# A change to a kernel

A Trainium2 kernel in Tile for eight cores. Each change is traced through the code before it is run; then its result is given, and at the end why.

## The inputs

From the reference program:

~~~python
D_MODEL = 1024
BATCH = 1
SEQ = 512
DEPTH = 1
DEC_BATCH = 1
DEC_SEQ = 1024
PAST_LEN = 128
HEAD_DIM = 128
A_Q_HEADS = 8
A_KV_HEADS = 2
A_HALF_WINDOW = 128
A_BLOCK = 128
B_GROUPS = ((128, 1), (512, 4), (2048, 16))
B_HEADS = 4
B_BLOCK = 64
D_FF = 4 * D_MODEL
ROPE_THETA = 10000.0
EPS = 1e-6
NEG = -1e30
A_Q = A_Q_HEADS * HEAD_DIM
A_KV = A_KV_HEADS * HEAD_DIM
B_W = B_HEADS * HEAD_DIM
N_B = len(B_GROUPS)
D_IN = A_Q + 2 * A_KV + 3 * N_B * B_W + 2 * D_MODEL
kernel_name = "hybrid_window_dilated_encoder"
_drawn_inputs = setup_float32
def setup_float32(seed: int = 0) -> dict:
    key = jax.random.key(0)
    ks = jax.random.split(key, 14)
    f32 = jnp.float32
    def nrm(k, shape, scale):
        return jax.random.normal(k, shape, f32) * scale
    return {
        "x_prompt": nrm(ks[0], (BATCH, SEQ, D_MODEL), 1.0),
        "x_sample": nrm(ks[1], (DEC_BATCH, DEC_SEQ, D_MODEL), 1.0),
        "w_in": nrm(ks[2], (DEPTH, D_MODEL, D_IN), D_MODEL ** -0.5),
        "sink": nrm(ks[3], (DEPTH, A_Q_HEADS), 0.5),
        "w_a": nrm(ks[4], (DEPTH, A_Q, D_MODEL), A_Q ** -0.5),
        "w_b": nrm(ks[5], (DEPTH, B_W, D_MODEL), B_W ** -0.5),
        "w_o": nrm(ks[6], (DEPTH, D_MODEL, D_MODEL), D_MODEL ** -0.5),
        "g_pre_mix": 1.0 + nrm(ks[7], (DEPTH, D_MODEL), 0.1),
        "g_post_mix": 1.0 + nrm(ks[8], (DEPTH, D_MODEL), 0.1),
        "g_pre_mlp": 1.0 + nrm(ks[9], (DEPTH, D_MODEL), 0.1),
        "g_post_mlp": 1.0 + nrm(ks[10], (DEPTH, D_MODEL), 0.1),
        "w_1": nrm(ks[11], (DEPTH, D_MODEL, D_FF), D_MODEL ** -0.5),
        "w_2": nrm(ks[12], (DEPTH, D_FF, D_MODEL), D_FF ** -0.5),
    }
def setup_float32(seed=0):
    import zlib
    import numpy as np
    out = dict(_drawn_inputs(seed))
    spreads = {}
    factors = {'sink': 8.0}
    for name, (base, spread) in spreads.items():
        noise = np.random.default_rng([zlib.crc32(name.encode()), seed]).standard_normal(out[name].shape)
        drawn = base * np.exp(spread * noise) if base else spread * noise
        out[name] = __import__('jax').numpy.asarray(drawn.astype(out[name].dtype))
    for name, factor in factors.items():
        out[name] = (out[name] * factor).astype(out[name].dtype)
    return out
def setup_inputs():
    return {k: jnp.asarray(v).astype(jnp.bfloat16) for k, v in setup_float32(0).items()}
~~~

## The kernel

This version passes the check below.

~~~python
from contextlib import ExitStack
import numpy as np
import ml_dtypes
import concourse.bass as bass
from concourse import mybir
BF = mybir.dt.bfloat16
F32 = mybir.dt.float32
ACT = mybir.ActivationFunctionType
ALU = mybir.AluOpType
AX = mybir.AxisListType
GROUPS = [list(range(8))]
EPS = 1e-6
NEG = -1e30
SQ = float(128.0 ** -0.5)
CORES = ("core_a", "core_b", "hbm")
def input_shard_spec():
    return {"x_prompt": (None, CORES, None), "x_sample": (None, CORES, None)}
def _bf(a):
    return np.ascontiguousarray(a.astype(ml_dtypes.bfloat16))
def _token_pos(r):
    a, b = np.arange(32), np.arange(64)
    return np.concatenate([64 * r + 2 * a, 64 * r + 2 * a + 1, 128 * r + 2 * b, 128 * r + 2 * b + 1])
def _tables():
    inv = np.power(10000.0, -np.arange(64, dtype=np.float32) / 64).astype(np.float32)
    t = np.zeros((8, 128, 2, 192), np.float32)
    for r in range(8):
        ang = inv[:, None] * _token_pos(r).astype(np.float32)[None, :]
        t[r, :64, 0] = t[r, 64:, 0] = np.cos(ang)
        t[r, :64, 1] = np.sin(ang)
        t[r, 64:, 1] = -np.sin(ang)
    return _bf(t)
NAT_S = np.concatenate([2 * np.arange(64), 2 * np.arange(64) + 1])
NAT_P = np.concatenate([64 * s + 2 * np.arange(32) + e for s in range(2) for e in range(2)])
MA, MB1, MB4, MB16, NM = (3, 0), (10, 6), 14, 17, 18
def _masks():
    m = np.zeros((2, 128, NM, 128), np.float32)
    def put(p, i, ok):
        m[p, :, i] = np.where(ok, 0.0, NEG)
    o = np.arange(128)
    for p in range(2):
        for seq, nat in ((0, NAT_P), (1, NAT_S)):
            for j in range(3):
                put(p, MA[seq] + j, np.abs(nat[None, :] + 128 * (j - 1) - nat[:, None]) <= 128)
            for j in range(4):
                put(p, MB1[seq] + j, np.abs(nat[None, :] + 128 * (j - 1) - (2 * o + p)[:, None]) <= 64)
        for j in range(3):
            d = o[None, :] + 128 * (j - 1) - o[:, None]
            put(p, MB4 + j, (np.abs(d) <= 128) & (d % 2 == 0))
        put(p, MB16, (o[None, :] - o[:, None]) % 8 == 0)
    return _bf(m)
def kernel(tc, ins, outs):
    nc = tc.nc
    rope_d = nc.inline_tensor(_tables(), name="c_rope")
    mask_d = nc.inline_tensor(_masks(), name="c_mask")
    id_d = nc.inline_tensor(_bf(np.eye(128)), name="c_id")
    pid = nc.partition_id()
    par = pid % 2
    whole = ExitStack()
    whole.enter_context(tc.manual_schedule(engines={mybir.EngineType.PE, mybir.EngineType.SP}))
    cp = whole.enter_context(tc.sbuf_pool(name="const", bufs=1))
    small = whole.enter_context(tc.sbuf_pool(name="small", bufs=6))
    wpool = whole.enter_context(tc.sbuf_pool(name="wpool", bufs=11))
    pp = whole.enter_context(tc.psum_pool(name="pp", bufs=2))
    phB = ExitStack()
    pb = phB.enter_context(tc.sbuf_pool(name="pb", bufs=1, side="right"))
    atp = phB.enter_context(tc.sbuf_pool(name="attn", bufs=3, side="right"))
    ph1 = ExitStack()
    p1 = ph1.enter_context(tc.sbuf_pool(name="p1", bufs=1))
    tmp = ph1.enter_context(tc.sbuf_pool(name="tmp", bufs=2))
    warm = small.tile([1, 1], F32, name="warm")
    nc.vector.memset(warm[:], 0.0)
    nc.scalar.activation(out=warm[:], in_=warm[:], func=ACT.Sqrt)
    NOWN = (64, 128)
    xo = [p1.tile([NOWN[k], 1024], BF, name=f"xo{k}") for k in range(2)]
    xv = [ins[nm][0].rearrange("(i two) d -> two i d", two=2) for nm in ("x_prompt", "x_sample")]
    def x_load(eng, k, e):
        h = NOWN[k] // 2
        eng.dma_start(out=xo[k][e * h:(e + 1) * h, :], in_=xv[k][e])
    x_load(nc.sync, 1, 0)
    x_load(nc.scalar, 1, 1)
    ident = cp.tile([128, 128], BF, name="ident")
    nc.sync.dma_start(out=ident[:], in_=id_d[:, :])
    grow = cp.tile([32, 128], BF, name="grow")
    gcols = cp.tile([128, 4, 8], F32, name="gcols")
    GAINS = ("g_pre_mix", "g_post_mix", "g_pre_mlp", "g_post_mlp")
    def g_load(eng, k):
        eng.dma_start(out=grow[8 * k:8 * k + 8, :], in_=ins[GAINS[k]][0].rearrange("(c p) -> c p", p=128))
    g_load(nc.scalar, 0)
    x_load(nc.sync, 0, 0)
    x_load(nc.sync, 0, 1)
    rope_t = cp.tile([128, 2, 192], BF, name="rope_t")
    queue = []
    SYNC = mybir.DependencyInfo(mybir.DependencyClass.Sync, mybir.DependencyReason.DATA)
    def load(out, in_):
        d = nc.sync.dma_start(out=out, in_=in_)
        if len(queue) >= 3:
            tc.add_manual_dep(d.ins, queue[-3], SYNC)
        queue.append(d.ins.name)
    def wunit(src, c, parts=2):
        t = wpool.tile([128, 4096], BF, name="wslot")
        v = t[:].rearrange("p (c n) -> p c n", c=c)
        n = v.shape[2] // parts
        for q in range(parts):
            load(v[:, :, q * n:(q + 1) * n], src[:, :, q * n:(q + 1) * n])
        return v
    w_in = ins["w_in"][0].rearrange("(c p) n -> p c n", p=128)
    win_unit = lambda col: wunit(w_in[:, :, col:col + 512], 8)
    wA = [win_unit(0)]
    nc.sync.dma_start(out=rope_t[:], in_=rope_d[bass.ds(pid, 1)].rearrange("o p k n -> (o p) k n"))
    wA += [win_unit(512 * k) for k in range(1, 3)]
    sinkb = cp.tile([128, 1], BF, name="sinkb")
    sinkf = cp.tile([128, 1], F32, name="sinkf")
    with nc.allow_non_contiguous_dma(reason="sink"):
        nc.sync.dma_start(out=sinkb[:], in_=ins["sink"][:, bass.ds(pid, 1)].to_broadcast([128, 1]))
    wB1 = [win_unit(3072 + 512 * k) for k in range(2)]
    for k in range(1, 4):
        g_load(nc.sync, k)
    mask = pb.tile([128, NM, 128], BF, name="mask")
    mask_src = mask_d[bass.ds(par, 1)].rearrange("o p j k -> (o p) j k")
    wB1.append(win_unit(3072 + 1024))
    load(mask[:, :6, :], mask_src[:, :6, :])
    eps1 = cp.tile([128, 1], F32, name="eps1")
    nc.vector.memset(eps1[:], 1024 * EPS)
    eps4 = cp.tile([128, 1], F32, name="eps4")
    nc.vector.memset(eps4[:], 4096 * EPS)
    ones = cp.tile([128, 128], BF, name="ones")
    nc.vector.memset(ones[:], 1.0)
    hTo = p1.tile([128, 8, 192], BF, name="hTo")
    hN = cp.tile([128, 8, 192], BF, name="hN")
    xTo = cp.tile([128, 8, 192], F32, name="xTo")
    rsn = cp.tile([128, 2], F32, name="rsn")
    rsd = cp.tile([128, 2], F32, name="rsd")
    rsT = cp.tile([128, 192], BF, name="rsT")
    ph0 = ExitStack()
    p0 = ph0.enter_context(tc.psum_pool(name="p0", bufs=4))
    def gains(lo, hi, pool, nm):
        pt = pool.tile([128, 4, 128], F32, name=nm)
        nc.tensor.matmul(pt[:, 0, :8 * (hi - lo)], lhsT=grow[:8 * hi] if lo == 0 else grow[:], rhs=ident[:8 * hi, 8 * lo:8 * hi], start=True, stop=True)
        nc.vector.tensor_scalar(out=gcols[:, lo:hi, :], in0=pt[:, 0, :8 * (hi - lo)].rearrange("p (k c) -> p k c", c=8),
                                scalar1=32.0, scalar2=None, op0=ALU.mult)
        if hi > 2:
            nc.vector.tensor_copy(gcols[:, 2, :], pt[:, 0, 8 * (2 - lo):8 * (3 - lo)])
    def transpose_in(k, q):
        n, o = NOWN[k], 64 * k
        pt = p0.tile([128, 4, 128], F32, name="p0")
        for kk in range(4):
            c = 4 * q + kk
            nc.tensor.matmul(pt[:, kk, :n], lhsT=xo[k][:, c * 128:(c + 1) * 128], rhs=ident[:n, :n], start=True, stop=True)
        nc.vector.tensor_tensor(out=hTo[:, 4 * q:4 * q + 4, o:o + n], in0=pt[:, :, :n],
                                in1=gcols[:, 0, 4 * q:4 * q + 4].unsqueeze(2).to_broadcast([128, 4, n]), op=ALU.mult)
        nc.scalar.copy(xTo[:, 4 * q:4 * q + 4, o:o + n], pt[:, :, :n])
    def norm_in(k):
        n = NOWN[k]
        ss = small.tile([128, 2], F32, name="ss")
        junk = tmp.tile([128, 1024], BF, name="junk", bufs=1)
        nc.scalar.activation(out=junk[:n], in_=xo[k][:], func=ACT.Square, accum_out=ss[:n, 0:1])
        nc.scalar.activation(out=ss[:n, 1:2], in_=ss[:n, 0:1], func=ACT.Sqrt, bias=eps1[:n])
        nc.vector.reciprocal(rsn[:n, k:k + 1], ss[:n, 1:2])
        nc.gpsimd.tensor_copy(rsd[:n, k:k + 1], rsn[:n, k:k + 1])
        if k == 0:
            nc.gpsimd.tensor_copy(rsd[64:128, 0:1], rsn[:64, 0:1])
        dg = small.tile([128, 128], BF, name="dg")
        nc.vector.tensor_scalar(out=dg[:n], in0=ident[:n], scalar1=rsn[:n, k:k + 1], scalar2=None, op0=ALU.mult)
        return dg
    gains(0, 1, p0, "p0")
    for q in range(2):
        transpose_in(1, q)
        transpose_in(0, q)
    dg = [norm_in(0), norm_in(1)]
    def norm_rows():
        pt = p0.tile([128, 512], F32, name="p0")
        for k in range(2):
            n, o = NOWN[k], 64 * k
            nc.tensor.matmul(pt[:, o:o + n], lhsT=ones[:n], rhs=dg[k][:n, :n], start=True, stop=True)
        nc.vector.tensor_tensor(out=rope_t[:], in0=rope_t[:], in1=pt[:, :192].unsqueeze(1).to_broadcast([128, 2, 192]), op=ALU.mult)
        nc.scalar.copy(rsT[:], pt[:, :192])
    cosb = lambda m: rope_t[:, 0:1, :].to_broadcast([128, m, 192])
    def qk_tiles(w, c0, m, scale, between=None):
        raw = tmp.tile([128, 4, 192], BF, name="raw")
        for e0 in range(0, m, 2):
            if e0:
                yield
            ps = pp.tile([128, 2, 256], F32, name="pp")
            for e in range(2):
                col = c0 + 128 * (e0 + e)
                for c in range(8):
                    nc.tensor.matmul(ps[:, e, :192], lhsT=w[:, c, col:col + 128], rhs=hTo[:, c, :], start=(c == 0), stop=(c == 7))
            if between and e0 == 2:
                between()
            nc.scalar.activation(out=raw[:, e0:e0 + 2, :], in_=ps[:, :, :192], func=ACT.Copy, scale=scale)
        t1 = tmp.tile([128, 4, 192], BF, name="t1")
        t2 = tmp.tile([128, 4, 192], BF, name="t2")
        nc.vector.tensor_tensor(out=t1[:, :m], in0=raw[:, :m], in1=cosb(m), op=ALU.mult)
        for a, b in ((0, 64), (64, 0)):
            nc.vector.tensor_tensor(out=t2[a:a + 64, :m], in0=raw[b:b + 64, :m],
                                    in1=rope_t[b:b + 64, 1:2, :].to_broadcast([64, m, 192]), op=ALU.mult)
        yield t1[:, :m], t2[:, :m]
    def whole_qk(*a, **kw):
        *_, t = qk_tiles(*a, **kw)
        return t
    def add(out, a, b):
        nc.vector.tensor_tensor(out=out, in0=a, in1=b, op=ALU.add)
    def put_all(sp, ss_, t, dup):
        m = 8 // dup
        for dst, lo, n in ((sp, 0, 64), (ss_, 64, 128)):
            a, b = (z[:, :, lo:lo + n] for z in t)
            if dup > 1:
                dst = dst.rearrange("p (m d) n -> p m d n", d=dup)
                for d in range(dup):
                    add(dst[:, :, d, :], a, b)
            else:
                add(dst, a, b)
    def put_parity(sp, ss_, t):
        for dst, lo, n in ((sp, 0, 32), (ss_, 64, 64)):
            a, b = (z[:, :, lo:lo + 2 * n].rearrange("p m (e n) -> p m e n", e=2) for z in t)
            add(dst.rearrange("p (m e) n -> p m e n", e=2), a, b)
    def v_tiles(w, c0, m, dup, vp, vs, ks=(0, 1), split=True):
        for k in ks:
            n, o, dst = NOWN[k], 64 * k, (vp, vs)[k]
            ps = pp.tile([128, 512], F32, name="pp")
            halves = [(0, m)] if k else [(0, m // 2), (m // 2, m)]
            for c in range(8):
                for h, (lo, hi) in enumerate(halves):
                    nc.tensor.matmul(ps[64 * h:64 * h + n, :(hi - lo) * 128], lhsT=hTo[:, c, o:o + n],
                                     rhs=w[:, c, c0 + lo * 128:c0 + hi * 128], start=(c == 0), stop=(c == 7))
            for h in range(2):
                ms = m // 2
                p0_, c0_ = (0, ms * 128 * h) if k else (64 * h, 0)
                dv = dst[:n, dup * ms * h:dup * ms * (h + 1)].rearrange("p (m d) n -> p m d n", d=dup)
                src = ps[p0_:p0_ + n, c0_:c0_ + ms * 128].rearrange("p (m n) -> p m n", n=128).unsqueeze(2).to_broadcast([n, ms, dup, 128])
                sc = rsd[p0_:p0_ + n, k:k + 1]
                if h and split:
                    nc.vector.tensor_scalar(out=dv, in0=src, scalar1=sc, scalar2=None, op0=ALU.mult)
                else:
                    nc.scalar.activation(out=dv, in_=src, func=ACT.Copy, scale=sc)
    def exchange(name, moves):
        with tc.collective(replica_groups=GROUPS, shared_outs=[d for d, _, _ in moves], sems=1, stream=name) as cc:
            (recv,) = cc.sems
            inc = 0
            for d, s, pat in moves:
                inc += cc.remote_dma_broadcast_einops(d, s, remote_sem=recv, rearrange=pat)
            cc.wait_inc(recv, inc, acquire=[d for d, _, _ in moves])
    PAT = "R p S f -> S p R f"
    PATD = "R p S f -> S R p f"
    def pair(pool, tag, kind, fp, fs):
        s = tmp.tile([128, 8 * 192], BF, name=f"send{kind}")
        sp = s[:, :8 * fp].rearrange("p (r n) -> p r n", r=8)
        ss_ = s[:, 8 * fp:8 * (fp + fs)].rearrange("p (r n) -> p r n", r=8)
        rp = pool.tile([128, 8, fp], BF, name=f"rp{tag}")
        rs_ = pool.tile([128, 8, fs], BF, name=f"rs{tag}")
        return sp, ss_, rp[:], rs_[:]
    def nat_bufs(pool, tag):
        vp = tmp.tile([64, 8, 128], BF, name="vp")
        vs = tmp.tile([128, 8, 128], BF, name="vs")
        rp = pool.tile([64, 8, 128], BF, name=f"rvp{tag}")
        v = pool.tile([128, 12, 128], BF, name=f"v{tag}")
        return vp, vs, rp, v
    def nat_moves(b):
        return [(b[2][:], b[0][:], PAT), (b[3][:, 4:12, :], b[1][:], PAT)]
    def nat_place(b):
        r = b[2][:].rearrange("p (t two) f -> two p t f", two=2)
        nc.gpsimd.tensor_copy(b[3][0:64, 0:4, :], r[0])
        nc.gpsimd.tensor_copy(b[3][64:128, 0:4, :], r[1])
        return b[3]
    def own_bufs(tag):
        vp = tmp.tile([64, 8, 128], BF, name="vp")
        vs = tmp.tile([128, 8, 128], BF, name="vs")
        dp = nc.dram_tensor(f"dvp{tag}", [8, 64, 128], BF)
        ds_ = nc.dram_tensor(f"dvs{tag}", [8, 128, 128], BF)
        return vp, vs, dp, ds_
    def own_moves(b):
        return [(b[2][:, :, :], b[0][:], PATD), (b[3][:, :, :], b[1][:], PATD)]
    def own_place(tag, b):
        v = pb.tile([128, 6, 128], BF, name=f"v{tag}")
        ds_ = b[3].rearrange("(t two) p f -> two p t f", two=2)
        dp = b[2].rearrange("(t four) p f -> four p t f", four=4)
        for k in range(2):
            nc.sync.dma_start(out=v[64 * k:64 * k + 64, 2:6, :], in_=ds_[k][bass.ds(par * 64, 64)])
        for k in range(4):
            nc.sync.dma_start(out=v[32 * k:32 * k + 32, 0:2, :], in_=dp[k][bass.ds(par * 32, 32)])
        return v
    qA, kA = pair(p1, "qA", "q", 64, 128), pair(p1, "kA", "k", 64, 128)
    for k in range(2):
        t = whole_qk(wA[k], 0, 4, SQ, between=(lambda: (norm_rows(), ph0.close())) if k == 0 else None)
        for dst, lo, n in ((qA[0], 0, 64), (qA[1], 64, 128)):
            add(dst[:, 4 * k:4 * k + 4, :], t[0][:, :, lo:lo + n], t[1][:, :, lo:lo + n])
    put_all(kA[0], kA[1], whole_qk(wA[2], 0, 2, 1.0), 4)
    bA = nat_bufs(p1, "A")
    v_tiles(wA[2], 256, 2, 4, bA[0], bA[1], split=False)
    def qk_moves(q, k):
        return [(q[2], q[0], PAT), (q[3], q[1], PAT), (k[2], k[0], PAT), (k[3], k[1], PAT)]
    exchange("A", qk_moves(qA, kA) + nat_moves(bA))
    nc.vector.tensor_copy(sinkf[:], sinkb[:])
    qB, kB, vB = {}, {}, {}
    def proj_B(g, ws):
        q = pair(pb, f"q{g}", "q", 32, 64)
        k = pair(pb, f"k{g}", "k", 64, 128) if g == 0 else pair(pb, f"k{g}", "k", 32, 64)
        b = nat_bufs(pb, "B0") if g == 0 else own_bufs(f"B{g}")
        gq = qk_tiles(ws[0], 0, 4, SQ)
        gk = qk_tiles(ws[1], 0, 4, 1.0)
        def q1():
            put_parity(q[0], q[1], next(gq))
        def k1():
            if g == 0:
                put_all(k[0], k[1], next(gk), 2)
            else:
                put_parity(k[0], k[1], next(gk))
        def v1():
            v_tiles(ws[2], 0, 4, 2, b[0], b[1], (1,))
            exchange(f"B{g}", qk_moves(q, k) + (nat_moves if g == 0 else own_moves)(b))
            qB[g], kB[g], vB[g] = q[2:], k[2:], b
        return [lambda: next(gq), q1, lambda: next(gk), k1, lambda: v_tiles(ws[2], 0, 4, 2, b[0], b[1], (0,)), v1]
    sB1 = proj_B(1, wB1)
    for f in sB1[:4]:
        f()
    nc.gpsimd.tensor_tensor(out=hN[:], in0=hTo[:], in1=rsT[:].unsqueeze(1).to_broadcast([128, 8, 192]), op=ALU.mult)
    gains(1, 4, pp, "pp")
    nat_place(bA)
    wB2 = [win_unit(1536 + 3072 + 512 * k) for k in range(3)]
    wB0 = [win_unit(1536 + 512 * k) for k in range(3)]
    load(mask[:, 6:, :], mask_src[:, 6:, :])
    psS = phB.enter_context(tc.psum_pool(name="psS", bufs=3))
    psT = phB.enter_context(tc.psum_pool(name="psT", bufs=2))
    psO = phB.enter_context(tc.psum_pool(name="psO", bufs=1))
    sendA = p1.tile([128, 8, 192], BF, name="sendA")
    recvA = cp.tile([128, 8, 192], BF, name="recvA")
    sendB = [pb.tile([128, 8, n], BF, name=f"sendB{n}") for n in (32, 64)]
    recvB = [cp.tile([128, 8, n], BF, name=f"recvB{n}") for n in (32, 64)]
    def att_s(runs, vt, sink, out_write):
        n = len(vt)
        nb = (n + 3) // 4
        S = [psS.tile([128, 512], F32, name="S") for _ in range(nb)]
        mx = small.tile([128, 8], F32, name="mx")
        nm = small.tile([128, 1], F32, name="nm")
        den = small.tile([128, 4], F32, name="den")
        P = atp.tile([128, 385 if n <= 3 else 1408], BF, name="P3" if n <= 3 else "P11", bufs=3 if n <= 3 else 2)
        wid = [min(512, n * 128 - 512 * b) for b in range(nb)]
        seg = 0
        for b in range(nb):
            todo = []
            for c0, m, mi, kap, qap in runs:
                lo, hi = max(c0, 4 * b), min(c0 + m, 4 * b + 4)
                if lo < hi:
                    cols = slice((lo - 4 * b) * 128, (hi - 4 * b) * 128)
                    nc.tensor.matmul(S[b][:, cols], lhsT=qap, rhs=kap[:, (lo - c0) * 128:(hi - c0) * 128], start=True, stop=True, skip_group_check=True)
                    mk = mask[:, mi:mi + 1, :].to_broadcast([128, hi - lo, 128]) if mi == MB16 else mask[:, mi + lo - c0:mi + hi - c0, :]
                    todo.append((S[b][:, cols].rearrange("p (j k) -> p j k", k=128), mk))
            for sv, mk in todo:
                nc.vector.tensor_tensor_reduce(out=sv, in0=sv, in1=mk, scale=1.0,
                                               scalar=sinkf[:, 0:1] if sink else -3e38, op0=ALU.add, op1=ALU.max, accum_out=mx[:, seg:seg + 1])
                seg += 1
        if sink:
            nc.vector.tensor_copy(S[0][:, wid[0]:wid[0] + 1], sinkf[:])
            wid[0] += 1
        nc.vector.tensor_reduce(out=nm[:], in_=mx[:, :seg], axis=AX.X, op=ALU.max, negate=True)
        for b in range(nb):
            nc.scalar.activation(out=P[:, 512 * b:512 * b + wid[b]], in_=S[b][:, :wid[b]], func=ACT.Exp, bias=nm[:, 0:1], accum_out=den[:, b:b + 1])
        nd = nb
        return dict(n=n, P=P, den=den, nd=nd, vt=vt, out_write=out_write)
    def att_t(st):
        n, P = st["n"], st["P"]
        ds_ = small.tile([128, 1], F32, name="ds")
        nc.vector.tensor_reduce(out=ds_[:], in_=st["den"][:, :st["nd"]], axis=AX.X, op=ALU.add)
        st["rd"] = rd = small.tile([128, 1], F32, name="rd")
        nc.vector.reciprocal(rd[:], ds_[:])
        st["PT"] = PT = atp.tile([128, 3 if n <= 3 else 11, 128], BF, name="PT3" if n <= 3 else "PT11", bufs=3 if n <= 3 else 2)
        step_ = n if n <= 3 else (n + 1) // 2
        for b0 in range(0, n, step_):
            m = min(step_, n - b0)
            pt = psT.tile([128, 8, 128], BF, name="pt")
            for k in range(m):
                nc.tensor.transpose(pt[:, k, :], P[:, (b0 + k) * 128:(b0 + k + 1) * 128], ident[:])
            (nc.vector.tensor_copy if b0 == 0 and n > 3 else nc.scalar.copy)(PT[:, b0:b0 + m, :], pt[:, :m, :])
    def att_v(st):
        n = st["n"]
        o = psO.tile([128, 512], F32, name="o")[:, :128]
        for k in range(n):
            nc.tensor.matmul(o, lhsT=st["PT"][:, k, :], rhs=st["vt"][k], start=(k == 0), stop=(k == n - 1))
        st["ob"] = ob = atp.tile([128, 128], BF, name="ob")
        nc.vector.tensor_scalar(out=ob[:], in0=o, scalar1=st["rd"][:, 0:1], scalar2=None, op0=ALU.mult)
    def att_o(st):
        oT = psT.tile([128, 8, 128], BF, name="pt")[:, 0, :]
        nc.tensor.transpose(oT, st["ob"][:], ident[:])
        st["out_write"](oT)
    flat = lambda t: t.rearrange("p r f -> p (r f)")
    def attn_A(seq, i):
        NB, nb0 = ((4, 0), (8, 4))[seq]
        q, k = flat(qA[2 + seq]), flat(kA[2 + seq])
        js = [j for j in range(i - 1, i + 2) if 0 <= j < NB]
        run = (0, len(js), MA[seq] + js[0] - (i - 1), k[:, js[0] * 128:(js[-1] + 1) * 128], q[:, i * 128:(i + 1) * 128])
        def wr(oT):
            if seq == 0:
                nc.scalar.copy(sendA[:, 2 * i:2 * i + 2, 0:64], oT.rearrange("p (d c) -> p d c", d=2))
            else:
                nc.scalar.copy(sendA[:, i, 64:192], oT)
        return att_s([run], [bA[3][:, nb0 + j, :] for j in js], True, wr)
    def attn_B(seq, i):
        NB, NT, nb0, ot0 = ((4, 2, 0, 0), (8, 4, 4, 2))[seq]
        js = [j for j in range(2 * i - 1, 2 * i + 3) if 0 <= j < NB]
        ts_ = [t for t in range(i - 1, i + 2) if 0 <= t < NT]
        n1, n4 = len(js), len(ts_)
        qs = slice(i * 128, (i + 1) * 128)
        q = [flat(qB[g][seq])[:, qs] for g in range(3)]
        k = [flat(kB[g][seq]) for g in range(3)]
        runs = [(0, n1, MB1[seq] + js[0] - (2 * i - 1), k[0][:, js[0] * 128:(js[-1] + 1) * 128], q[0]),
                (n1, n4, MB4 + ts_[0] - (i - 1), k[1][:, ts_[0] * 128:(ts_[-1] + 1) * 128], q[1]),
                (n1 + n4, NT, MB16, k[2], q[2])]
        vt = [vB[0][3][:, nb0 + j, :] for j in js] + [vB[1][:, ot0 + t, :] for t in ts_] + [vB[2][:, ot0 + t, :] for t in range(NT)]
        def wr(oT):
            if seq == 0:
                nc.scalar.copy(sendB[0][:, 4 * i:4 * i + 4, :], oT.rearrange("p (d c) -> p d c", d=4))
            else:
                nc.scalar.copy(sendB[1][:, 2 * i:2 * i + 2, :], oT.rearrange("p (d c) -> p d c", d=2))
        return att_s(runs, vt, False, wr)
    sB2, sB0 = proj_B(2, wB2), proj_B(0, wB0)
    blocksA = [lambda i=i: attn_A(0, i) for i in range(4)] + [lambda i=i: attn_A(1, i) for i in range(8)]
    sg = [cp.tile([128, 8, 192], BF, name=f"sg{k}") for k in range(2)]
    wg = []
    more_g = lambda: wg.append(win_unit(6144 + 512 * len(wg)))
    def gate(k, m2, lo=0, hi=192):
        ps = pp.tile([128, 2, 256], F32, name="pp")
        for e in range(2):
            m = 2 * m2 + e
            for c in range(8):
                nc.tensor.matmul(ps[:, e, lo:hi], lhsT=wg[k][:, c, m * 128:(m + 1) * 128], rhs=hN[:, c, lo:hi], start=(c == 0), stop=(c == 7))
        m0 = 4 * (k % 2) + 2 * m2
        nc.scalar.activation(out=sg[k // 2][:, m0:m0 + 2, lo:hi], in_=ps[:, :, lo:hi], func=ACT.Tanh, scale=0.5)
    G = [lambda g=g: gate(g // 2, g % 2) for g in range(8)]
    def place(g):
        vB[g] = own_place(f"B{g}", vB[g])
    fill = {2: [sB2[0], more_g], 3: [sB2[1]], 4: [sB2[2], more_g], 5: [sB2[3], sB2[4], lambda: place(1), more_g],
            6: [sB2[5]], 7: [sB0[0], sB0[1], more_g], 8: [sB0[2]], 9: [sB0[3], lambda: place(2)], 10: sB0[4:],
            11: [G[0]], 12: [G[1]], 13: [G[2]], 14: [G[3]]}
    for f in sB1[4:]:
        f()
    st = {}
    for i in range(len(blocksA) + 4):
        if i < len(blocksA):
            st[i] = blocksA[i]()
        for f in fill.get(i, []):
            f()
        for d, f in ((2, att_t), (3, att_v), (4, att_o)):
            if 0 <= i - d < len(blocksA):
                f(st[i - d])
    exchange("oA", [(recvA[:], sendA[:], PAT)])
    ph1.close()
    nat_place(vB[0])
    ph2 = ExitStack()
    p2 = ph2.enter_context(tc.sbuf_pool(name="p2", bufs=1, reuse_waits="tile"))
    t2p = ph2.enter_context(tc.sbuf_pool(name="t2p", bufs=2, reuse_waits="tile"))
    half = lambda nm, k: ins[nm][0].rearrange("(c p) n -> p c n", p=128)[:, :, 512 * k:512 * k + 512]
    wa = [wunit(half("w_a", k), 8) for k in range(2)]
    wb = wunit(ins["w_b"][0].rearrange("(c p) n -> p c n", p=128), 4)
    wo = [wunit(half("w_o", k), 8) for k in range(2)]
    w1 = [wunit(half("w_1", k), 8) for k in range(2)]
    more_w1 = lambda: w1.append(wunit(half("w_1", len(w1)), 8))
    bank = [lambda: pp.tile([128, 512], F32, name="pp")] * 2
    mixin = p2.tile([128, 8, 192], BF, name="mixin")
    ya = p2.tile([128, 8, 192], BF, name="ya")
    def step_a(part, m0=0):
        lo, n = ((0, 64), (64, 128))[part]
        per = 512 // n
        ps = bank[0]().rearrange("p (m n) -> p m n", n=n)
        for m in range(per):
            for c in range(8):
                col = (m0 + m) % 4 * 128
                nc.tensor.matmul(ps[:, m, :], lhsT=wa[(m0 + m) // 4][:, c, col:col + 128], rhs=recvA[:, c, lo:lo + n], start=(c == 0), stop=(c == 7))
        nc.vector.scalar_tensor_tensor(out=ya[:, m0:m0 + per, lo:lo + n], in0=sg[0][:, m0:m0 + per, lo:lo + n], scalar=1.0,
                                       in1=ps, op0=ALU.add, op1=ALU.mult)
    def step_b(part):
        r = recvB[min(part, 1)][:].rearrange("p (h e) c -> p h e c", e=2)
        ps = bank[0]().rearrange("p (m n) -> p m n", n=64)
        for m in range(8):
            for c in range(4):
                nc.tensor.matmul(ps[:, m, :], lhsT=wb[:, c, m * 128:(m + 1) * 128], rhs=r[:, c, part - 1] if part else r[:, c],
                                 start=(c == 0), stop=(c == 3))
        lo = 64 * part
        yb = t2p.tile([128, 8, 64], F32, name="yb", bufs=1)
        nc.vector.scalar_tensor_tensor(out=yb[:], in0=sg[1][:, :, lo:lo + 64], scalar=1.0, in1=ps, op0=ALU.add, op1=ALU.mult)
        nc.vector.tensor_tensor(out=mixin[:, :, lo:lo + 64], in0=yb[:], in1=ya[:, :, lo:lo + 64], op=ALU.add)
    def mm_part(lhs_of, src, nk, m0, per, part):
        ps = bank[0]().rearrange("p (m n) -> p m n", n=64)
        for e in range(per):
            for c in range(nk):
                nc.tensor.matmul(ps[:, e, :], lhsT=lhs_of(c, m0 + e), rhs=src[:, c, 64 * part:64 * part + 64], start=(c == 0), stop=(c == nk - 1))
        return ps[:, :per, :]
    def rstd(sq, eps):
        ssp = bank[1]()
        for c in range(8):
            nc.tensor.matmul(ssp[:, :64], lhsT=ones[:], rhs=sq[:, c, :], start=(c == 0), stop=(c == 7))
        sd = t2p.tile([128, 64], F32, name="sd2")
        nc.scalar.activation(out=sd[:], in_=ssp[:, :64], func=ACT.Sqrt, bias=eps[:])
        rs = t2p.tile([128, 1, 64], F32, name="rs2")
        nc.vector.reciprocal(rs[:, 0, :], sd[:])
        return rs[:].to_broadcast([128, 8, 64])
    def gcol(k, m0, m):
        return gcols[:, k, m0:m0 + m].unsqueeze(2).to_broadcast([128, m, 64])
    tt = nc.vector.tensor_tensor
    x2 = p2.tile([128, 8, 192], F32, name="x2")
    h2 = p2.tile([128, 8, 192], BF, name="h2")
    u = p2.tile([128, 32, 192], BF, name="u")
    sq2 = p2.tile([128, 8, 192], BF, name="sq2")
    cols = lambda part: slice(64 * part, 64 * part + 64)
    def mixer(part):
        sq = t2p.tile([128, 8, 64], BF, name="sq")
        mix = t2p.tile([128, 8, 64], F32, name="mix")
        v = mm_part(lambda c, m: wo[m // 4][:, c, (m % 4) * 128:(m % 4 + 1) * 128], mixin, 8, 0, 8, part)
        nc.scalar.activation(out=sq[:], in_=v, func=ACT.Square)
        tt(out=mix[:], in0=v, in1=gcol(1, 0, 8), op=ALU.mult)
        yield
        rs = rstd(sq, eps4)
        tt(out=mix[:], in0=mix[:], in1=rs, op=ALU.mult)
        tt(out=x2[:, :, cols(part)], in0=mix[:], in1=xTo[:, :, cols(part)], op=ALU.add)
        tt(out=h2[:, :, cols(part)], in0=x2[:, :, cols(part)], in1=gcol(2, 0, 8), op=ALU.mult)
        nc.scalar.activation(out=sq2[:, :, cols(part)], in_=x2[:, :, cols(part)], func=ACT.Square)
    def ffn1(part):
        for m0 in range(0, 32, 8):
            v = mm_part(lambda c, m: w1[m // 4][:, c, (m % 4) * 128:(m % 4 + 1) * 128], h2, 8, m0, 8, part)
            r = t2p.tile([128, 8, 64], BF, name="r")
            nc.scalar.activation(out=r[:], in_=v, func=ACT.Relu)
            tt(out=u[:, m0:m0 + 8, cols(part)], in0=r[:], in1=r[:], op=ALU.mult)
            yield
    def finish(part):
        last = part == 2
        sq = t2p.tile([128, 8, 64], BF, name="sq")
        yg = t2p.tile([128, 8, 64], BF, name="yg")
        yn = pyn.tile([64, 8, 128], BF, name="yn")
        ss = bank[1]()
        if last:
            xh = t2p.tile([128, 8, 64], BF, name="xh", bufs=1)
            xl = t2p.tile([128, 8, 64], BF, name="xl", bufs=1)
            xn = t2p.tile([64, 1024], F32, name="xn", bufs=1)
            et = small.tile([128, 1], F32, name="et")
        def prep():
            nc.scalar.copy(xh[:], x2[:, :, cols(part)])
            tt(out=xl[:], in0=x2[:, :, cols(part)], in1=xh[:], op=ALU.subtract)
        def residual():
            for q in range(2):
                pt = bank[0]()
                for c in range(4):
                    o = pt[:64, c * 128:(c + 1) * 128]
                    nc.tensor.matmul(o, lhsT=xh[:, 4 * q + c, :], rhs=ident[:], start=True, stop=False)
                    nc.tensor.matmul(o, lhsT=xl[:, 4 * q + c, :], rhs=ident[:], start=False, stop=True)
                nc.scalar.copy(xn[:, 512 * q:512 * q + 512], pt[:64, :])
            for c in range(8):
                nc.tensor.matmul(ss[:64, 1:2], lhsT=sq2[:, c, cols(part)], rhs=ones[:, 0:1], start=(c == 0), stop=(c == 7))
            e2 = small.tile([128, 1], F32, name="e2")
            nc.vector.tensor_scalar(out=e2[:64], in0=ss[:64, 1:2], scalar1=1024 * EPS, scalar2=None, op0=ALU.add)
            nc.vector.tensor_scalar(out=et[:64], in0=e2[:64], scalar1=e2[:64, 0:1], scalar2=EPS / 1024, op0=ALU.mult, op1=ALU.mult)
        def evac2(v, m0, per):
            nc.scalar.activation(out=sq[:, m0:m0 + per, :], in_=v, func=ACT.Square)
            tt(out=yg[:, m0:m0 + per, :], in0=v, in1=gcol(3, m0, per), op=ALU.mult)
        def back(c0, c1):
            for c in range(c0, c1):
                nc.tensor.transpose(yn[:, c, :], yg[:, c, :], ident[:])
        if part == 0:
            ps = pp.tile([128, 512], F32, name="pp").rearrange("p (m n) -> p m n", n=64)
            for c in range(32):
                for m in range(8):
                    nc.tensor.matmul(ps[:, m, :], lhsT=w2[c // 4][:, c % 4, m * 128:(m + 1) * 128], rhs=u[:, c, cols(part)],
                                     start=(c == 0 and m == 0), stop=(c == 31), skip_group_check=True)
                if c % 4 == 3:
                    if c == 31:
                        evac2(ps, 0, 8)
                    yield
        else:
            for m0 in range(0, 8, 2):
                if last and m0 == 4:
                    prep()
                if last and m0 == 6:
                    residual()
                    back(0, 4)
                v = mm_part(lambda c, m: w2[c // 4][:, c % 4, m * 128:(m + 1) * 128], u, 32, m0, 2, part)
                evac2(v, m0, 2)
                yield
        mine = t2p.tile([64, 1024], BF, name="mine")
        if last:
            for c in range(8):
                nc.tensor.matmul(ss[:64, 0:1], lhsT=sq[:, c, :], rhs=ones[:, 0:1], start=(c == 0), stop=(c == 7))
            back(4, 8)
            sd = small.tile([128, 1], F32, name="sd3")
            nc.scalar.activation(out=sd[:64], in_=ss[:64, 0:1], func=ACT.Sqrt, bias=et[:64])
            rs = small.tile([128, 1], F32, name="rs3")
            nc.vector.reciprocal(rs[:64], sd[:64])
        else:
            for k, src in ((0, sq[:]), (1, sq2[:, :, cols(part)])):
                for c in range(8):
                    nc.tensor.matmul(ss[:, 64 * k:64 * k + 64], lhsT=ones[:], rhs=src[:, c, :], start=(c == 0), stop=(c == 7))
            e2 = t2p.tile([128, 64], F32, name="e2b")
            nc.vector.tensor_scalar(out=e2[:], in0=ss[:, 64:128], scalar1=1024 * EPS, scalar2=None, op0=ALU.add)
            nc.vector.scalar_tensor_tensor(out=e2[:], in0=e2[:], scalar=EPS / 1024, in1=e2[:], op0=ALU.mult, op1=ALU.mult)
            tt(out=e2[:], in0=ss[:, :64], in1=e2[:], op=ALU.add)
            nc.scalar.activation(out=e2[:], in_=e2[:], func=ACT.Sqrt)
            rs = t2p.tile([128, 1, 64], F32, name="rs2")
            nc.vector.reciprocal(rs[:, 0, :], e2[:])
            z = t2p.tile([128, 8, 64], F32, name="mix")
            tt(out=z[:], in0=yg[:], in1=rs[:].to_broadcast([128, 8, 64]), op=ALU.mult)
            yg = t2p.tile([128, 8, 64], BF, name="yg")
            tt(out=yg[:], in0=z[:], in1=x2[:, :, cols(part)], op=ALU.add)
            yield
            back(0, 8)
        v = outs[min(part, 1)][0].rearrange("(r i two) d -> two i r d", r=8, two=2)
        for q in range(2):
            f = slice(512 * q, 512 * q + 512)
            y = yn[:, 4 * q:4 * q + 4, :].rearrange("p c n -> p (c n)")
            if last:
                nc.vector.scalar_tensor_tensor(out=mine[:, f], in0=y, scalar=rs[:64, 0:1], in1=xn[:, f], op0=ALU.mult, op1=ALU.add)
            else:
                nc.scalar.copy(mine[:, f], y)
            t = wpool.tile([128, 4096], BF, name="wslot")
            every = t[:64].rearrange("p (r f) -> p r f", r=8)
            with tc.collective(replica_groups=GROUPS, shared_outs=[every], sems=1, stream=f"out{part}{q}") as cc:
                (recv,) = cc.sems
                inc = cc.remote_dma_broadcast_einops(every, mine[:, f], remote_sem=recv, repeat="R p f -> S p R f")
                cc.wait_inc(recv, inc, acquire=[every])
            if part == 0:
                for e in range(2):
                    nc.sync.dma_start(out=v[e][:, :, f], in_=every[32 * e:32 * e + 32])
            else:
                nc.sync.dma_start(out=v[part - 1][:, :, f], in_=every)
    def step(g):
        return next(g, None)
    mx_ = [mixer(p) for p in range(3)]
    f1 = [ffn1(p) for p in range(3)]
    fin = [finish(p) for p in range(3)]
    more2 = lambda: (more_w1(), more_w1())
    S = {("p", i): (lambda i=i: attn_B(0, i)) for i in range(2)}
    S.update({("s", i): (lambda i=i: attn_B(1, i)) for i in range(4)})
    st = {}
    def first(*b):
        st[b] = S[b]()
    T, V, O = (lambda *b: att_t(st[b])), (lambda *b: att_v(st[b])), (lambda *b: att_o(st[b]))
    M = lambda p: step(mx_[p])
    GP = [lambda m=m: gate(3, m, 0, 64) for m in range(2)]
    GS = [lambda m=m: gate(3, m, 64, 192) for m in range(2)]
    first("p", 0), G[4]()
    first("p", 1), T("p", 0), G[5](), V("p", 0), more_w1(), more_w1()
    first("s", 0), T("p", 1), O("p", 0), GP[0](), V("p", 1), GP[1](), O("p", 1), more_w1()
    exchange("oBp", [(recvB[0][:], sendB[0][:], PAT)])
    first("s", 1), T("s", 0), step_a(0), V("s", 0)
    first("s", 2), T("s", 1), O("s", 0), GS[0](), V("s", 1), GS[1](), more_w1()
    first("s", 3), T("s", 2), O("s", 1), step_b(0), V("s", 2), step_a(1, 0), M(0)
    tc.keep_in_program_order(nc.scalar.activation(out=warm[:], in_=warm[:], func=ACT.Sqrt))
    T("s", 3), O("s", 2), M(0), V("s", 3), step_a(1, 4), more_w1(), more_w1(), O("s", 3)
    exchange("oBs", [(recvB[1][:], sendB[1][:], PAT)])
    phB.close()
    w2p = ph2.enter_context(tc.sbuf_pool(name="w2p", bufs=1, side="right", reuse_waits="tile"))
    pm = ph2.enter_context(tc.psum_pool(name="pm", bufs=3, reuse_waits="tile"))
    pn = ph2.enter_context(tc.psum_pool(name="pn", bufs=1, reuse_waits="tile"))
    pyn = ph2.enter_context(tc.psum_pool(name="pyn", bufs=2, reuse_waits="tile"))
    bank = [lambda: pm.tile([128, 512], F32, name="pm"), lambda: pn.tile([128, 512], F32, name="pn")]
    w2_src = ins["w_2"][0].rearrange("(c p) n -> p c n", p=128)
    w2 = []
    for k in range(5):
        t = w2p.tile([128, 4, 1024], BF, name=f"w2_{k}")
        load(t[:], w2_src[:, 4 * k:4 * k + 4, :])
        w2.append(t)
    for it in (f1[0], f1[0], 1, 2, mx_[1], mx_[2], mx_[1], f1[0], mx_[2], f1[0]):
        if isinstance(it, int):
            step_b(it)
        else:
            step(it)
    for k in (1, 2):
        for _ in f1[k]:
            pass
    for k in range(5, 8):
        w2.append(wunit(w2_src[:, 4 * k:4 * k + 4, :], 4))
    for _ in range(8):
        step(fin[0])
    for k in (1, 2):
        for i in range(4):
            step(fin[k])
            if i in (0, 2):
                step(fin[k - 1])
    step(fin[2])
    ph2.close()
    whole.close()
~~~

## The check

Each version is built for the chip and then run in the instruction-level simulator with its race detector on. The run must end, and the outputs must be finite and agree with the reference within bounds. A version can fail by a data race, a semaphore race, a deadlock, NaN or inf, wrong values, a read of memory that it has not written, or a refusal by the build. The simulator fills memory that was never written with NaN and refuses most reads of bytes that still belong to an earlier tile. Tile gives a tile its slot at its first write; tiles of one tag take their slots in the order in which the code first writes them, while other ready work may be reordered; a deadlock over slots is found when the kernel is built.

## Change 1, to the kernel above

~~~diff
--- before.py
+++ after.py
@@ -2,7 +2,7 @@
 import numpy as np
 import ml_dtypes
 import concourse.bass as bass
-from concourse import mybir
+from concourse import libnrt, mybir
 BF = mybir.dt.bfloat16
 F32 = mybir.dt.float32
 ACT = mybir.ActivationFunctionType
@@ -599,25 +599,41 @@
             tt(out=yg[:], in0=z[:], in1=x2[:, :, cols(part)], op=ALU.add)
             yield
             back(0, 8)
-        v = outs[min(part, 1)][0].rearrange("(r i two) d -> two i r d", r=8, two=2)
-        for q in range(2):
-            f = slice(512 * q, 512 * q + 512)
+        fs = [slice(512 * q, 512 * q + 512) for q in range(2)]
+        every = [wpool.tile([128, 4096], BF, name="wslot")[:64].rearrange("p (r f) -> p r f", r=8) for _ in fs]
+        for q, f in enumerate(fs):
             y = yn[:, 4 * q:4 * q + 4, :].rearrange("p c n -> p (c n)")
             if last:
                 nc.vector.scalar_tensor_tensor(out=mine[:, f], in0=y, scalar=rs[:64, 0:1], in1=xn[:, f], op0=ALU.mult, op1=ALU.add)
             else:
                 nc.scalar.copy(mine[:, f], y)
-            t = wpool.tile([128, 4096], BF, name="wslot")
-            every = t[:64].rearrange("p (r f) -> p r f", r=8)
-            with tc.collective(replica_groups=GROUPS, shared_outs=[every], sems=1, stream=f"out{part}{q}") as cc:
-                (recv,) = cc.sems
-                inc = cc.remote_dma_broadcast_einops(every, mine[:, f], remote_sem=recv, repeat="R p f -> S p R f")
-                cc.wait_inc(recv, inc, acquire=[every])
+        if last:
+            to_root(every, [mine[:, f] for f in fs], f"out{part}")
+        else:
+            for q, f in enumerate(fs):
+                with tc.collective(replica_groups=GROUPS, shared_outs=[every[q]], sems=1, stream=f"out{part}{q}") as cc:
+                    (recv,) = cc.sems
+                    inc = cc.remote_dma_broadcast_einops(every[q], mine[:, f], remote_sem=recv, repeat="R p f -> S p R f")
+                    cc.wait_inc(recv, inc, acquire=[every[q]])
+        v = outs[min(part, 1)][0].rearrange("(r i two) d -> two i r d", r=8, two=2)
+        for q, f in enumerate(fs):
             if part == 0:
                 for e in range(2):
-                    nc.sync.dma_start(out=v[e][:, :, f], in_=every[32 * e:32 * e + 32])
+                    nc.sync.dma_start(out=v[e][:, :, f], in_=every[q][32 * e:32 * e + 32])
             else:
-                nc.sync.dma_start(out=v[part - 1][:, :, f], in_=every)
+                nc.sync.dma_start(out=v[part - 1][:, :, f], in_=every[q])
+    def to_root(every, mine, name):
+        with tc.collective(replica_groups=GROUPS, shared_outs=every, sems=len(mine), stream=name) as cc:
+            for arm in tc.SwitchCoreId([mybir.EngineType.Pool], n=128):
+                r = arm.logical % 8
+                cores = [libnrt.logical_to_physical_core_id(arm.logical - r + k) for k in range(8)]
+                root = libnrt.PhysicalAddress.from_phys(cores[0])
+                masks = [libnrt.get_dma_mask_from_physical(c, cores[0]) for c in cores]
+                for q in range(len(mine)):
+                    cc.remote_dma(every[q][:, r, :], mine[q], remote_sem=cc.sems[q], pid=root.pnc, routing_id=root.rid, dma_engine_mask=masks[r])
+                if r == 0:
+                    for q in range(len(mine)):
+                        cc.wait_inc(cc.sems[q], sum(bin(m).count("1") for m in masks), acquire=[every[q]])
     def step(g):
         return next(g, None)
     mx_ = [mixer(p) for p in range(3)]
~~~

### Trace

1. The diff by hunks.
- The import line adds `libnrt`.
- In `finish`, both `every` views (tag `wslot`, 64 partitions, 8 × 512 bf16) are made in a list before the `q` loop. Both halves of `mine` are filled before any send.
- For parts 0 and 1, the same two broadcasts run, one collective per half with one semaphore.
- For part 2, `to_root(every, [mine[:, f] for f in fs], "out2")` replaces the two broadcasts. It is one collective with two semaphores and an arm per core on Pool.
- The output DMAs move behind all collectives and index `every[q]`.
- `to_root` is new: `remote_dma` into `every[q][:, r, :]`, with `wait_inc` under `if r == 0`.

2. Names and times. Does `finish` call `to_root` before it is defined? `finish` is a generator; its body first runs at `step(fin[0])`, after the `def to_root` line has executed in the enclosing scope. Inside `to_root`, the parameter `mine` is a list of two views and `len(mine)` is 2, so `sems=2` matches `cc.sems[0]` and `cc.sems[1]`. The names bind.

3. Shapes. `every[q]` is [64, 8, 512], so `every[q][:, r, :]` is [64, 512]. `mine[:, f]` is [64, 512] as well, and both are bf16 in SBUF. At r = 0, 3 and 7 the destination byte columns are 0..1023, 3072..4095 and 7168..8191 of an 8192-byte row. Eight senders therefore fill all 4096 elements of the row with no overlap. The layout agrees with what `v[part - 1][:, :, f]`, dims i, r, d, consumes.

4. Slots of `wslot`. Does holding two at once deadlock? The tag has 11 slots. The last weights in it are the three `w_2` units k = 5..7, all read by the matmuls of `fin[2]` before its tail begins. For parts 0 and 1 the two tiles are first written in order q = 0, 1, as before, and each tile is released after its output DMA. For parts 0 and 1, the tile for q = 1 no longer follows the DMA of q = 0 in code order, but it needs only a second slot out of 11, and older slots hold `w1` tiles whose readers are earlier. No cycle over slots appears.

5. Parts 0 and 1 values. `mine[:, f]` is written by `nc.scalar.copy` from `yn` for q = 0 and 1, then broadcast. The output DMA for each half follows a `wait_inc(..., acquire=[every[q]])` on that half. Within a core the same writer precedes the same reader, and `back(0, 8)` still fills `yn` first. This part keeps its meaning.

6. Part 2 on the root. Core r sends both halves with `dma_engine_mask=masks[r]`, where the mask is computed for the pair (core r, core 0). Core 0 waits for `sum(bin(m).count("1") for m in masks)` on each of two separate semaphores. The Trainium skill's DMA page explains that each participating engine posts its own increment after its data and that only the full count means all data landed. If each remote send posts one increment per mask bit, the total over eight masks is the full count. Each half has its own semaphore, so q = 1 completions cannot satisfy the q = 0 wait. How `remote_dma` turns a mask into increments is not printed; nothing printed contradicts the count.

7. Is the root's slot free when a peer writes it? The collective names `shared_outs=every`, as the former ones named `[every]`, and all eight cores enter it. The peer readiness handshake was carried by that collective form; its lines are not printed. No removed line carried a separate handshake.

8. Part 2 on cores 1 to 7. Which instruction writes their local `every[q]`? In every arm the target is `pid=root.pnc, routing_id=root.rid`, with `root` made from `cores[0]`. Hand trips:
- r = 0 sends to core 0, slice 0.
- r = 3 sends to core 0, slice 3.
- r = 7 sends to core 0, slice 7.
No trip targets core 3 or core 7. The removed `remote_dma_broadcast_einops(every, ..., repeat="R p f -> S p R f")` was what delivered data to every core, and the removed `wait_inc` stood on all of them. On r ≠ 0 neither a write nor a wait remains.

9. Who reads there? After `to_root` the code runs, outside any arm or condition,
`nc.sync.dma_start(out=v[part - 1][:, :, f], in_=every[q])`.
It sits in the common instruction stream, so core 5, for instance, reads 64 partitions × 8192 bytes of its local slot twice. Those bytes were last filled by a `wunit` load or an earlier out tile of the same tag. `t[:64]` and the two new views are never filled by a memset or local copy. `shared_outs` tells the builder that the collective writes the tile, which lets the build allocate it, but no bytes arrive on these cores. The read thus reaches bytes of a previous tile on seven cores out of eight.

10. Could it be harmless because only core 0's output is used? The printed check says outputs must agree and that most reads of an earlier tile's bytes are refused. No printed line limits that to core 0, and `input_shard_spec` covers inputs only. The read happens on the seven cores regardless of where the output is compared. If the stale read were tolerated and only the root compared, the result would be correct, since step 6 gives the root all slices.

11. Engine neighbours. Scalar and Vector writes of `mine` precede the Pool sends through tile tracking. PSUM is touched only by the unchanged reads of `yn`.

12. Weighing. The import, shapes, slots and root count hold on the printed lines. The defect is the unconditional output DMA on cores 1 to 7 from `every[q]`, which no instruction fills on those cores after `to_root`. It is certain on every schedule. The forecast is a refusal of stale or unwritten bytes; wrong values on those cores would follow if the read were allowed, and a pass remains possible only if the non-root cores are not examined.

Verdict before the run: it reads memory that it has not written, or goes out of bounds (chance of passing: 30 in 100).

### Result

The version read memory that it had not written, or went out of bounds.

~~~text
concourse.bass_interp.WorkerFailure: Worker process crashed during simulation: 2 (exit code 1), 3 (exit code 1), 4 (exit code 1), 5 (exit code 1), 6 (exit code 1), 7 (exit code 1), 8 (exit code 1)
Worker 2 raised RuntimeError: Attempt to read data for sbuf tensor wslot_4116 (id: 346) accessed memory that's potentially conflicting with
- wslot_1535 (line 100, id: 251)
(The other workers' errors are in this exception's `raised`, and on stderr.)
~~~

## Trying a fix

Steps 8 and 9 found this fault. The message, for worker 2, names `wslot_4116` as the tile read and `wslot_1535` as the conflicting earlier tile. Workers 2 to 8 crash and worker 1 does not, which fits one root. A repair can confine the part 2 output read to the arm that receives data.

~~~diff
--- before.py
+++ after.py
@@ -608,6 +608,8 @@
             else:
                 nc.scalar.copy(mine[:, f], y)
+        v = outs[min(part, 1)][0].rearrange("(r i two) d -> two i r d", r=8, two=2)
         if last:
-            to_root(every, [mine[:, f] for f in fs], f"out{part}")
+            to_root(every, [mine[:, f] for f in fs], [v[part - 1][:, :, f] for f in fs], f"out{part}")
+            return
         else:
             for q, f in enumerate(fs):
@@ -616,5 +618,4 @@
                     inc = cc.remote_dma_broadcast_einops(every[q], mine[:, f], remote_sem=recv, repeat="R p f -> S p R f")
                     cc.wait_inc(recv, inc, acquire=[every[q]])
-        v = outs[min(part, 1)][0].rearrange("(r i two) d -> two i r d", r=8, two=2)
         for q, f in enumerate(fs):
             if part == 0:
@@ -623,5 +624,5 @@
             else:
                 nc.sync.dma_start(out=v[part - 1][:, :, f], in_=every[q])
-    def to_root(every, mine, name):
+    def to_root(every, mine, dst, name):
         with tc.collective(replica_groups=GROUPS, shared_outs=every, sems=len(mine), stream=name) as cc:
             for arm in tc.SwitchCoreId([mybir.EngineType.Pool], n=128):
@@ -635,4 +636,5 @@
                     for q in range(len(mine)):
                         cc.wait_inc(cc.sems[q], sum(bin(m).count("1") for m in masks), acquire=[every[q]])
+                        nc.gpsimd.dma_start(out=dst[q], in_=every[q])
     def step(g):
         return next(g, None)
~~~

Only the r = 0 arm now reads `every[q]`, and that read waits for the arm's announced count, so the stale read is gone on the other seven cores. Both root sends precede the first such wait on Pool. Open risks are the mask count, which the first fault may have hidden, a plain DMA inside the collective, and a comparison of the outputs of cores 1 to 7, which no longer receive part 2. A pass is somewhat likelier than not. Chance of passing: 60 in 100.

The patched version passed the check.

The pass confirms that only the root needs the part 2 store; with the masks and the count unchanged, it found no fault in them, in the simulator only, as the patched version was not run on a chip. The patch cures the fault and keeps the sends to one root. It gives up storing part 2's output on seven cores, and moves the root's two stores from `nc.sync` to `nc.gpsimd`. Parts 0 and 1 still broadcast, so their stores need no mending.

## Why change 1 failed

The deciding rule is the checker's: most reads of bytes that still belong to an earlier tile are refused, and the output DMA's read of `every[q]` is one of them. Before the change, the `repeat="R p f -> S p R f"` pushes filled both landing tiles on every core, so a store common to all cores was safe. Naming a tile in `shared_outs` fills nothing. On a chip the stale bytes would likely reach only outputs that the check does not need; this was not run.

The trace in hindsight. Steps 8 and 9 decided it. Two phrases are false. Step 9's "its local slot twice" should be two slots, each read once, since `every[0]` and `every[1]` are separate tiles held together. Step 8 says that on r ≠ 0 "neither a write nor a wait remains". The write is gone, but `wait_inc` by default executes nothing; a reader after the join waits for the largest count over the arms, and the join pads the others, so the DMA there neither hangs nor lacks a wait.

Step 10's doubt is settled: in the patched version seven cores store nothing for part 2, and it passes. Steps 6 and 7 rested on unprinted lines about mask increments and readiness; the patched version passed with them unchanged in the simulator.

To carry over. When a broadcast is replaced by sends to one root, check every read of the landing tile that still runs on all cores: each needs a local write there or must be confined to the root.
